# A change to a kernel

A Trainium2 kernel in Tile. Each change is traced through the code before it is run; then its result is given, and at the end why.

## The inputs

From the reference program:

~~~python
D_MODEL = 1024
BATCH = 1
SEQ = 256
DEPTH = 2
N_EVEN = (DEPTH + 1) // 2
N_ODD = DEPTH // 2
N_SUB = 3
D_FF = 2816
EPS = 1e-6
POOL_WINDOWS = (2, 4, 8, 16)
POOL_GROUPS = len(POOL_WINDOWS)
POOL_WIDTH = D_MODEL // 2
POOL_GROUP_DIM = POOL_WIDTH // POOL_GROUPS
DIFF_HEADS = 4
DIFF_HEAD_DIM = 64
DIFF_V_DIM = 2 * DIFF_HEAD_DIM
DIFF_QK_WIDTH = DIFF_HEADS * 2 * DIFF_HEAD_DIM
DIFF_WIDTH = DIFF_HEADS * DIFF_V_DIM
Q_BLOCK = 128
EVEN_IN = POOL_WIDTH + 2 * DIFF_QK_WIDTH + DIFF_WIDTH
EVEN_MIX = POOL_WIDTH + DIFF_WIDTH
MLSTM_HEADS = 4
MLSTM_QK_DIM = 128
MLSTM_V_DIM = 256
MLSTM_CHUNK = 128
MLSTM_QK_WIDTH = MLSTM_HEADS * MLSTM_QK_DIM
MLSTM_V_WIDTH = MLSTM_HEADS * MLSTM_V_DIM
ODD_IN = 2 * MLSTM_QK_WIDTH + 2 * MLSTM_V_WIDTH + 2 * MLSTM_HEADS
ODD_MIX = MLSTM_V_WIDTH
kernel_name = "hybrid_pool_diffattn_mlstm_macaron_adaln"
~~~

The reference program's inputs, by name, type and shape:

~~~text
x: float32 [1, 256, 1024]
c: float32 [1, 1024]
w_mod: float32 [2, 1024, 9216]
b_mod: float32 [2, 9216]
norm_g: float32 [2, 3, 1024]
w_ffn_gate: float32 [2, 2, 1024, 2816]
w_ffn_up: float32 [2, 2, 1024, 2816]
w_ffn_down: float32 [2, 2, 2816, 1024]
w_in_even: float32 [1, 1024, 2048]
w_pool: float32 [1, 4, 128, 128]
pool_scale: float32 [1, 512]
diff_lambda: float32 [1, 4, 64]
diff_subln_g: float32 [1, 128]
w_out_even: float32 [1, 1024, 1024]
w_in_odd: float32 [1, 1024, 3080]
b_gates_odd: float32 [1, 2, 4]
mlstm_norm_g: float32 [1, 1024]
w_out_odd: float32 [1, 1024, 1024]
final_g: float32 [1024]
~~~

## The kernel

This version passes the check below.

~~~python
from contextlib import ExitStack
import concourse.bass as bass
import concourse.tile as tile
from concourse import mybir
from concourse.masks import make_identity
from concourse._compat import with_exitstack
F32 = mybir.dt.float32
F32R = mybir.dt.float32r
AF = mybir.ActivationFunctionType
ALU = mybir.AluOpType
AX = mybir.AxisListType
P = 128
D = 1024
T = 256
KT = D // P
FF = 2816
NF = FF // P
DEPTH = 2
NSUB = 3
EPS = 1e-6
NEG = -1.0e30
CHUNK_UNITS = 16
HALF_UNITS = 8
WINDOWS = (2, 4, 8, 16)
LAMBDA_INIT = 0.2
NH = 4
XC = T + 2
def _blocks(text):
    return [(v[0], int(v[1])) for v in text.split()]
EVEN_IN_ORDER = _blocks("q0 k0 v0 q1 k1 v1 q2 k2 v2 q3 k3 v3 u3 u2 u1 u0")
EVEN_OFF = {"u": 0, "q": 4, "k": 8, "v": 12}
EVEN_OUT_K = (4, 5, 6, 3, 2, 7, 1, 0)
ODD_IN_ORDER = _blocks("k0 q0 v0 v1 k1 q1 v2 v3 k2 q2 v4 v5 k3 q3 v6 v7 o0 o1 o2 o3 o4 o5 o6 o7")
ODD_OFF = {"q": 0, "k": 4, "v": 8, "o": 16}
NSTART = 8
NEARLY = 4
CONST_BASE = 16512
RAW_PHASE, HIGH_PHASE, LOW_PHASE = 128, 448, 192
SKIP = 192
START_BLOCKS = [(f, i) for f in range(NSTART) for i in range(2)]
PACK, PACK2 = {}, {}
def _lay(d, items):
    o = 0
    for n, w in items:
        d[n] = (o, o + w)
        o += w
    return o
NPACK = _lay(PACK, (("norm_g", 48), ("final_g", 8), ("b_mod", 144), ("pool_scale", 4), ("subln_g", 1),
                    ("mlstm_g", 8), ("b_gates", 1)))
NPACK2 = _lay(PACK2, (("w_gates", 64), ("w_pool", 512), ("lam", 256)))
def sweep(blocks, ks, group=2, late=1):
    blocks, ks = list(blocks), list(ks)
    for b in blocks[:group]:
        for k in ks[:-late]:
            yield b, k
    for k in ks[-late:]:
        for b in blocks[:group]:
            yield b, k
    for b in blocks[group:]:
        for k in ks:
            yield b, k
def ffn_blocks():
    return [(f, i) for f in range(NF) for i in range(2)]
def ffn_sweep(first):
    if not first:
        yield from sweep(ffn_blocks(), range(KT))
        return
    for k in range(KT):
        for b in START_BLOCKS:
            yield b, k
    for b in ffn_blocks()[len(START_BLOCKS):]:
        for k in range(KT):
            yield b, k
def weight_units():
    units = []
    for l in range(DEPTH):
        for s in range(2):
            units += [((("gate", "up")[i], l, s), k, f) for (f, i), k in ffn_sweep(l == 0 and s == 0)]
            units += [(("down", l, s), f, n) for n, f in sweep(range(KT), range(NF))]
            if s == 1:
                continue
            if l % 2 == 0:
                units += [(("in_even", l // 2), k, EVEN_OFF[a] + i) for (a, i), k in sweep(EVEN_IN_ORDER, range(KT))]
                units += [(("out_even", l // 2), k, n) for n, k in sweep(range(KT), EVEN_OUT_K, 3, 2)]
            else:
                units += [(("in_odd", l // 2), k, ODD_OFF[a] + i) for (a, i), k in sweep(ODD_IN_ORDER, range(KT))]
                units += [(("out_odd", l // 2), k, n) for n, k in sweep(range(KT), range(KT), 4, 2)]
    return units
def mod_order():
    out = []
    for g in range(0, DEPTH * NSUB * 3, 3):
        norm = [(g + w) * KT + k for k in range(KT) for w in range(2)]
        out += norm
        if g:
            out[-2 * KT:-2 * KT] = [(g - 1) * KT + k for k in range(KT)]
    return out + [(DEPTH * NSUB * 3 - 1) * KT + k for k in range(KT)]
MOD_POINTS = ((8, 8), (41, 32), (72, 44), (104, 56), (124, 68), (145, 72))
def mod_schedule(nchunks):
    out = []
    for j in range(nchunks):
        v = 8.0 if j <= MOD_POINTS[0][0] else 72.0
        for (a, va), (b, vb) in zip(MOD_POINTS, MOD_POINTS[1:]):
            if a < j <= b:
                v = va + (vb - va) * (j - a) / (b - a)
        out.append(int(v + 1e-9))
    return out
@with_exitstack
def trunk_kernel(ctx: ExitStack, tc: tile.TileContext, xT, crow, pack, pack2, wst, mst, outT):
    nc = tc.nc
    nchunks = wst.shape[0]
    const = ctx.enter_context(tc.tile_pool(name="const", bufs=1))
    raw_pool = ctx.enter_context(tc.tile_pool(name="raw", bufs=5))
    wh_pool = ctx.enter_context(tc.tile_pool(name="wh", bufs=4))
    wl_pool = ctx.enter_context(tc.tile_pool(name="wl", bufs=4))
    tmp = ctx.enter_context(tc.tile_pool(name="tmp", bufs=2))
    small = ctx.enter_context(tc.tile_pool(name="small", bufs=2))
    skip = ctx.enter_context(tc.tile_pool(name="skip", bufs=1))
    hids = [ctx.enter_context(tc.tile_pool(name="hid0", bufs=23))]
    skip2 = ctx.enter_context(tc.tile_pool(name="skip2", bufs=1))
    hids.append(ctx.enter_context(tc.tile_pool(name="hid1", bufs=23)))
    ps_one = ctx.enter_context(tc.tile_pool(name="ps_one", bufs=8, space=bass.MemoryType.PSUM))
    uid = [0]
    def nm(s):
        uid[0] += 1
        return f"{s}_{uid[0]}"
    def one():
        return ps_one.tile([P, 512], F32, tag="one", name=nm("one"))
    turn = [0]
    def slot(dt=F32, i=None):
        if i is None:
            i = turn[0] = 1 - turn[0]
        return hids[i].tile([P, T], dt, tag="hid", name=nm("hid"))
    def slots():
        return slot(F32R, 0), slot(F32R, 1)
    def scol(n, w=1, bufs=None):
        kw = {} if bufs is None else {"bufs": bufs}
        return small.tile([P, w], F32, tag=n, name=nm(n), **kw)
    at = [CONST_BASE]
    def fixed(name, w, dt=F32, shape=None):
        at[0] += -(-w * 4 // 32) * 32
        return const.tile(shape or [P, w], dt, name=name)
    def fill(pool, w, name):
        if w:
            pool.tile([P, w // 4], F32, name=name)
    def up_to(phase, mod):
        w = (phase - at[0]) % mod
        at[0] += w
        fill(const, w, nm("fill"))
    modc, xh, xl = [], [], []
    for i in range(2 * KT):
        if i % 2 == 0:
            up_to(RAW_PHASE, 256)
        if i == KT:
            up_to(RAW_PHASE + 256, 512)
        (xh if i < KT else xl).append(fixed(f"x{i}", XC, F32R))
        if i % 2 == 1 and len(modc) < DEPTH * NSUB * 3:
            modc += [fixed(f"mod{len(modc) + j}", KT) for j in range(6)]
    mhalf = fixed("mhalf", 2)
    wgh = fixed("wgh", 64, F32R)
    up_to(HIGH_PHASE, 512)
    xs = [[fixed(f"xs{k}", T, F32R)] for k in range(KT)]
    wgl = fixed("wgl", 64, F32R)
    up_to(LOW_PHASE, 512)
    for k in range(KT):
        xs[k].append(fixed(f"xs{k}l", T, F32R))
    pk = fixed("pk", NPACK)
    pk2 = fixed("pk2", NPACK2)
    cact = fixed("cact", D)
    xa = fixed("xa", KT * T, shape=[P, KT, T])
    x = [xa[:, k, :] for k in range(KT)]
    rext = fixed("rext", XC)
    ident = fixed("ident", P)
    ones = fixed("ones", P)
    gc, hg = fixed("gc", 1), fixed("hg", KT)
    ghalf = fixed("ghalf", DEPTH * NSUB * 3 * KT)
    mask2 = fixed("mask2", P, F32R)
    identr = fixed("identr", P, F32R)
    maskT = fixed("maskT", P)
    tri = fixed("tri", P)
    band = fixed("band", len(WINDOWS) * 3 * P, shape=[P, len(WINDOWS), 3 * P])
    up_to(0, 512)
    fill(skip, SKIP, "skip")
    fill(skip2, (LOW_PHASE - HIGH_PHASE) % 512, "skip2")
    def pcol(n, i=0, w=1):
        if n in PACK:
            return pk[:, PACK[n][0] + i:PACK[n][0] + i + w]
        return pk2[:, PACK2[n][0] + i:PACK2[n][0] + i + w]
    cr = raw_pool.tile([P, 2048], F32, tag="raw", name="cr")[0:1, 0:D]
    nc.scalar.dma_start(cr, crow)
    nc.scalar.dma_start(pk, pack)
    for k in range(0, KT, 4):
        nc.sync.dma_start(xa[:, k:k + 4, :], xT[:, k:k + 4, :])
    nc.vector.memset(ones, 1.0)
    onesr = xs[KT - 1][1]
    nc.vector.tensor_copy(onesr, ones[:, 0:1].broadcast_to([P, T]))
    junk = scol("junk", 1)
    nc.scalar.activation(junk, ones[:, 0:1], AF.Silu)
    warm = one()
    def warm_up(n):
        for _ in range(n):
            tc.keep_in_program_order(nc.tensor.matmul(warm[:, 0:T], lhsT=onesr[:, 0:P], rhs=onesr, start=True,
                                                         stop=True))
    for i in range(2):
        ps = one()
        nc.tensor.matmul(ps, lhsT=ones[0:1, :], rhs=cr[:, i * 512:(i + 1) * 512], start=True, stop=True)
        nc.scalar.activation(cact[:, i * 512:(i + 1) * 512], ps, AF.Silu)
    nc.vector.memset(mhalf, -0.5)
    nc.vector.memset(rext[:, T:XC], 1.0)
    make_identity(nc, ident)
    def constants():
        m3 = tmp.tile([P, 2, 3 * P], F32, tag="sc", name="m3")[:, 0, 0:P]
        g = nc.gpsimd
        def band_mask(w, lo, n, b):
            m = band[:, b, lo:lo + n]
            yield lambda: g.affine_select(out=m, in_=m, pattern=[[1, n]], compare_op=ALU.is_ge, fill=0.0,
                                          base=0, channel_multiplier=-1)
            yield lambda: g.affine_select(out=m, in_=m, pattern=[[-1, n]], compare_op=ALU.is_ge, fill=0.0,
                                          base=w - 1, channel_multiplier=1)
            yield lambda: g.tensor_tensor(out=m[:, 0:P], in0=m[:, 0:P], in1=ident, op=ALU.subtract)
        yield lambda: g.memset(m3, 0.0)
        yield lambda: g.affine_select(out=m3, in_=m3, pattern=[[-1, P]], compare_op=ALU.is_ge, fill=NEG, base=0,
                                      channel_multiplier=1)
        yield lambda: g.tensor_copy(mask2, m3)
        yield lambda: g.tensor_copy(identr, ident)
        yield lambda: g.memset(maskT, 0.0)
        yield lambda: g.affine_select(out=maskT, in_=maskT, pattern=[[1, P]], compare_op=ALU.is_ge,
                                      fill=NEG, base=0, channel_multiplier=-1)
        yield lambda: g.memset(tri, 1.0)
        yield lambda: g.affine_select(out=tri, in_=tri, pattern=[[1, P]], compare_op=ALU.is_ge,
                                      fill=0.0, base=0, channel_multiplier=-1)
        for b, w in enumerate(WINDOWS):
            yield lambda: g.memset(band[:, b, :], 1.0 / w)
            for t in range(w - 1):
                yield lambda: g.memset(band[:, b, t:t + 1], 1.0 / (t + 1))
            for lo, n in ((0, T), (T, P)):
                yield from band_mask(w, lo, n, b)
    def constants_lane(behind):
        for i, piece in enumerate(constants()):
            with tc.issue_after(behind):
                piece()
            if i % 2:
                yield 4
        nc.sync.dma_start(pk2, pack2)
        yield 64
        nc.gpsimd.tensor_copy(wgh, pcol("w_gates", 0, 64))
        nc.gpsimd.tensor_tensor(out=wgl, in0=pcol("w_gates", 0, 64), in1=wgh.bitcast(F32), op=ALU.subtract)
    mod_sched = mod_schedule(nchunks)
    mods = mod_order()
    mod_done = [0]
    mod_wait = []
    def mod_chunk(parts=1):
        m = mod_done[0]
        mod_done[0] += 1
        r = raw_pool.tile([P, 2048], F32, tag="raw", name=nm("rawm"))
        w = 2048 // parts
        for i in range(parts):
            nc.sync.dma_start(r[:, i * w:(i + 1) * w], mst[m][:, i * w:(i + 1) * w])
        mod_wait.append((m, r))
    def mod_column(n):
        g = n // KT
        if g % 3 == 2 and (g // 3) % NSUB != 1:
            return 0.5, ghalf[:, n:n + 1]
        return 1.0, pcol("b_mod", n)
    def mod_sums(keep, sums=None):
        while len(mod_wait) > keep:
            m, r = mod_wait[0]
            if sums is None:
                mod_wait.pop(0)
            for i in range(2) if sums is None else range(sums):
                n = mods[2 * m + i]
                if n in mod_ready:
                    continue
                ri = r[:, i * D:(i + 1) * D]
                factor, first = mod_column(n)
                nc.vector.tensor_tensor_reduce(
                    out=ri, in0=ri, in1=cact, scale=factor, scalar=first,
                    op0=ALU.mult, op1=ALU.add, accum_out=modc[n // KT][:, n % KT:n % KT + 1])
                mod_ready[n] = True
            if sums is not None:
                return
    mod_ready = {}
    def mod_step(fresh):
        if mod_wait and mods[2 * mod_wait[0][0]] in mod_ready:
            mod_sums(len(mod_wait) - 1)
        elif mod_wait and fresh:
            mod_sums(0, 1)
    whs, wls, raws = {}, {}, {}
    loaded, split_done, unit_next = [0], [0], [0]
    look = [2]
    def load_half(i):
        c, sl = i // 2, slice((i % 2) * 1024, (i % 2 + 1) * 1024)
        if i % 2 == 0:
            raws[c] = raw_pool.tile([P, 2048], F32, tag="raw", name=nm("raww"))
            loaded[0] = c + 1
        nc.sync.dma_start(raws[c][:, sl], wst[c][:, sl])
    def high(i):
        whs[i] = wh_pool.tile([P, 1024], F32R, tag="wh", name=nm("wh"))
        nc.scalar.activation(whs[i], raws[i // 2][:, (i % 2) * 1024:(i % 2 + 1) * 1024], AF.Copy)
    def split_to(h):
        while split_done[0] <= min(h, 2 * nchunks - 1):
            i = split_done[0]
            split_done[0] += 1
            c = i // 2
            if loaded[0] <= c:
                while mod_done[0] < mod_sched[c]:
                    mod_chunk()
                raws[c] = raw_pool.tile([P, 2048], F32, tag="raw", name=nm("raww"))
                nc.sync.dma_start(raws[c], wst[c])
                loaded[0] = c + 1
            src = raws[c][:, (i % 2) * 1024:(i % 2 + 1) * 1024]
            if i not in whs:
                high(i)
            wls[i] = wl_pool.tile([P, 1024], F32R, tag="wl", name=nm("wl"))
            ins = nc.vector.tensor_tensor(out=wls[i], in0=src, in1=whs[i].bitcast(F32), op=ALU.subtract)
            with tc.issue_after(ins.ins):
                mod_step(i % 2 == 1)
    lanes = []
    def step(lane):
        try:
            lane[1] = unit_next[0] + next(lane[0])
        except StopIteration:
            lanes.remove(lane)
    def spawn(gen):
        lanes.append([gen, unit_next[0]])
        step(lanes[-1])
    def tick():
        for lane in list(lanes):
            if lane in lanes and lane[1] <= unit_next[0]:
                step(lane)
    def run_until(cond):
        while not cond():
            assert lanes
            for lane in list(lanes):
                if lane in lanes:
                    step(lane)
    def unit():
        u = unit_next[0]
        h = u // HALF_UNITS
        split_to(h + look[0])
        tick()
        unit_next[0] += 1
        sl = slice((u % HALF_UNITS) * P, (u % HALF_UNITS + 1) * P)
        return whs[h][:, sl], wls[h][:, sl]
    def mm3(out, r, start, stop, skip=False):
        wh, wl = unit()
        rh, rl = r
        nc.tensor.matmul(out, lhsT=wh, rhs=rh, start=start, stop=False, skip_group_check=skip)
        nc.tensor.matmul(out, lhsT=wl, rhs=rh, start=False, stop=False, skip_group_check=skip)
        nc.tensor.matmul(out, lhsT=wh, rhs=rl, start=False, stop=stop, skip_group_check=skip)
    def gemm(order, ks, rhs, out, done, early=()):
        ks = list(ks)
        for b, k in order:
            r = (xh[k], xl[k]) if b in early else rhs(k)
            mm3(out(b), r, k == ks[0], k == ks[-1])
            if k == ks[-1]:
                done(b)
    def need_mod(g, k0=0, k1=KT):
        while not all(g * KT + k in mod_ready for k in range(k0, k1)):
            mod_sums(len(mod_wait) - 1)
    A_cols = {}
    def mod_cols(l, s, k):
        if (l, s) not in A_cols:
            A_cols[(l, s)] = scol("acol", KT)
        g = (l * NSUB + s) * 3
        for w in range(2):
            need_mod(g + w, k, k + 1)
        a = A_cols[(l, s)][:, k:k + 1]
        nc.vector.scalar_tensor_tensor(out=a, in0=modc[g + 1][:, k:k + 1], scalar=1.0,
                                       in1=pcol("norm_g", (l * NSUB + s) * KT + k), op0=ALU.add, op1=ALU.mult)
        return a, modc[g][:, k:k + 1]
    stat = {}
    def square(k, eng, alone=False):
        if k == 0:
            stat["acc"], stat["sq"] = tmp.tile([P, XC], F32, tag="acc", name=nm("acc"))[:, 0:T], None
            nc.scalar.activation(stat["acc"], x[k], AF.Square)
            return
        sq = tmp.tile([P, T], F32, tag="sq", name=nm("sq"))
        nc.scalar.activation(sq, x[k], AF.Square)
        if alone:
            stat["sq"] = sq
        else:
            eng.tensor_tensor(out=stat["acc"], in0=stat["acc"], in1=sq, op=ALU.add)
    def prep_x(k, key):
        ak, bk = mod_cols(*key, k)
        bk = bk.broadcast_to([P, 2])
        nc.scalar.activation(xh[k][:, 0:T], x[k], AF.Copy, scale=ak)
        nc.vector.scalar_tensor_tensor(out=xl[k][:, 0:T], in0=x[k], scalar=ak, in1=xh[k][:, 0:T].bitcast(F32),
                                       op0=ALU.mult, op1=ALU.subtract)
        nc.vector.tensor_copy(xh[k][:, T:XC], bk)
        nc.vector.tensor_tensor(out=xl[k][:, T:XC], in0=bk, in1=xh[k][:, T:XC].bitcast(F32), op=ALU.subtract)
    def rstd_cols(ss, n, width, tag):
        v = scol(tag + "v", width)
        nc.vector.tensor_scalar(out=v, in0=ss, scalar1=1.0 / n, scalar2=EPS, op0=ALU.mult, op1=ALU.add)
        r = scol(tag + "r", width)
        nc.gpsimd.tensor_tensor(out=r, in0=v, in1=mhalf[:, 0:width], op=ALU.pow)
        return r
    def stats_sum():
        ps = one()
        for i in range(2):
            sl = slice(i * P, (i + 1) * P)
            parts = [v for v in (stat["acc"], stat["sq"]) if v is not None]
            for j, v in enumerate(parts):
                nc.tensor.matmul(ps[:, i:i + 1], lhsT=v[:, sl], rhs=ones[:, 0:1], start=j == 0,
                                 stop=j == len(parts) - 1)
        r = rstd_cols(ps[:, 0:2], D, 2, "n")
        stat["rcol"] = r
    def stats_bcast():
        ps = one()
        for i in range(2):
            nc.tensor.matmul(ps[:, i * P:(i + 1) * P], lhsT=stat["rcol"][:, i:i + 1].broadcast_to([P, P]), rhs=ident,
                             start=True, stop=True)
        return ps[:, 0:T]
    ready = {"stats": False, "wait": [], "x": -1}
    def stats_lane(wait, key, then=None):
        yield wait
        stats_sum()
        yield 7
        ps = stats_bcast()
        nc.scalar.activation(rext[:, 0:T], ps, AF.Copy)
        ready["stats"] = True
        for f in ready["wait"]:
            f()
        ready["wait"] = []
        if then is not None:
            then()
        shift = modc[(key[0] * NSUB + key[1]) * 3]
        for k in range(KT):
            yield 4
            norm_x(k, rext[:, 0:T], A_cols[key][:, k:k + 1], shift[:, k:k + 1], xs[k])
            ready["x"] = k
    def norm_x(k, r, a, b, to):
        xn = tmp.tile([P, T], F32, tag="sq", name=nm("xn"))
        nc.vector.scalar_tensor_tensor(out=xn, in0=x[k], scalar=a, in1=r, op0=ALU.mult, op1=ALU.mult)
        nc.scalar.activation(to[0], xn, AF.Identity, bias=b)
        nc.vector.scalar_tensor_tensor(out=to[1], in0=xn, scalar=b, in1=to[0].bitcast(F32),
                                       op0=ALU.add, op1=ALU.subtract)
    def normed(k):
        run_until(lambda: ready["x"] >= k)
        return xs[k]
    def after_stats(f):
        if ready["stats"]:
            f()
        else:
            ready["wait"].append(f)
    def residual(l, s, n, ps, nxt):
        nc.vector.scalar_tensor_tensor(out=x[n], in0=ps, scalar=modc[(l * NSUB + s) * 3 + 2][:, n:n + 1], in1=x[n],
                                       op0=ALU.mult, op1=ALU.add)
        if nxt is not None:
            prep_x(n, nxt)
            square(n, nc.gpsimd)
        else:
            square(n, nc.gpsimd, n == KT - 1)
            nc.scalar.activation(fin[:, n, :], x[n], AF.Copy, scale=pcol("final_g", n))
    def to_x(l, s, order, ks, rhs, nxt):
        outs = {}
        def out(n):
            if n not in outs:
                outs[n] = one()
            return outs[n][:, 0:T]
        def done(n):
            if n == 0:
                need_mod((l * NSUB + s) * 3 + 2)
            residual(l, s, n, outs.pop(n)[:, 0:T], nxt)
        gemm(order, ks, rhs, out, done)
    def swiglu(f, hs, gate, bias_g, up, bias_u):
        sg = tmp.tile([P, T], F32, tag="sg", name=nm("sg"))
        nc.scalar.activation(sg, gate, AF.Silu, bias=bias_g)
        h = tmp.tile([P, XC], F32, tag="h", name=nm("h"))[:, 0:T]
        nc.vector.scalar_tensor_tensor(out=h, in0=up, scalar=bias_u, in1=sg, op0=ALU.add, op1=ALU.mult)
        hh, hl = slots()
        nc.scalar.activation(hh[:, 0:T], h, AF.Copy)
        nc.gpsimd.tensor_tensor(out=hl[:, 0:T], in0=h, in1=hh[:, 0:T].bitcast(F32), op=ALU.subtract)
        hs[f] = (hh[:, 0:T], hl[:, 0:T])
    def ffn(l, s, nxt):
        hs, ts = {}, {}
        early = [b for b in ffn_blocks() if b[0] < NEARLY]
        def done(b):
            f, i = b
            if i == 0:
                return
            if b not in early:
                g, u = (ts.pop((f, i))[:, 0:T] for i in range(2))
                swiglu(f, hs, g, 0.0, u, 0.0)
                return
            def evac():
                t = tmp.tile([P, 2, XC], F32, tag="t", name=nm("t"))
                for i in range(2):
                    nc.vector.tensor_tensor(out=t[:, i, :], in0=ts.pop((f, i))[:, 0:XC], in1=rext, op=ALU.mult)
                swiglu(f, hs, t[:, 0, 0:T], t[:, 0, T:T + 1], t[:, 1, 0:T], t[:, 1, T:T + 1])
            after_stats(evac)
        def out(b):
            if b not in ts:
                ts[b] = one()
            return ts[b][:, 0:XC] if b in early else ts[b][:, 0:T]
        ready["stats"], ready["x"] = False, -1
        spawn(stats_lane(15, (l, s)))
        gemm(ffn_sweep(False), range(KT), normed, out, done, early)
        to_x(l, s, sweep(range(KT), range(NF)), range(NF), lambda f: hs[f], nxt)
    def first_ffn(nxt):
        hs, ts, xn = {}, {}, []
        mod_chunk(2)
        for i in range(2):
            load_half(i)
        acc, sq = [slot()[:, 0:T] for _ in range(2)], [slot()[:, 0:T] for _ in range(KT)]
        for k in range(KT):
            to = acc[0] if k == 0 else acc[1] if k == 4 else sq[k]
            if k in (2, 3, 5, 6, 7):
                nc.scalar.activation(to, x[k], AF.Square)
            else:
                nc.vector.tensor_tensor(out=to, in0=x[k], in1=x[k], op=ALU.mult)
            if k % 4:
                last = nc.vector.tensor_tensor(out=acc[k // 4], in0=acc[k // 4], in1=to, op=ALU.add)
                tc.keep_in_program_order(last)
        warm_up(8)
        pss = one()
        for j, v in enumerate(acc):
            for i in range(2):
                tc.keep_in_program_order(
                    nc.tensor.matmul(pss[:, i:i + 1], lhsT=v[:, i * P:(i + 1) * P], rhs=ones[:, 0:1],
                                     start=j == 0 and i == 0, stop=j == 1, skip_group_check=True))
            warm_up((2, 7)[j])
        v = scol("nv", 2)
        with tc.issue_after(last.ins):
            mod_sums(0, 1)
        nv = nc.vector.tensor_scalar(out=v, in0=pss[:, 0:2], scalar1=1.0 / D, scalar2=EPS, op0=ALU.mult, op1=ALU.add)
        tc.keep_in_program_order(nv)
        stat["rcol"] = scol("nr", 2)
        pw = nc.gpsimd.tensor_tensor(out=stat["rcol"], in0=v, in1=mhalf, op=ALU.pow)
        after = nc.vector.tensor_copy(scol("after", 2), stat["rcol"])
        tc.keep_in_program_order(after)
        with tc.issue_after(after.ins):
            mod_sums(0)
        psb = stats_bcast()
        warm_up(4)
        def bank(f):
            if f not in ts:
                ts[f] = one()
            return ts[f]
        def out(b):
            f, i = b
            return bank(f)[:, i * T:(i + 1) * T]
        def done(b):
            f, i = b
            if i == 1:
                t = ts.pop(f)
                swiglu(f, hs, t[:, 0:T], 0.0, t[:, T:2 * T], 0.0)
        order = list(ffn_sweep(True))
        nb = len(START_BLOCKS)
        nh = 2
        look[0] = 0
        for k in range(KT):
            if k:
                mod_chunk()
                mod_sums(0)
            while nh * HALF_UNITS < (k + 1) * nb:
                load_half(nh)
                nh += 1
            a, b = mod_cols(0, 0, k)
            xn.append(slot()[:, 0:T])
            if k == 0:
                for i in range(2):
                    high(i)
            xi = nc.vector.scalar_tensor_tensor(out=xn[k], in0=x[k], scalar=a, in1=psb if k == 0 else rext[:, 0:T],
                                                op0=ALU.mult, op1=ALU.mult)
            xc = nc.scalar.activation(xs[k][0], xn[k], AF.Identity, bias=b)
            if k == 0:
                tc.keep_in_program_order(xc)
                tc.keep_in_program_order(nc.scalar.activation(rext[:, 0:T], psb, AF.Copy))
                with tc.issue_after(xi.ins):
                    split_to(1)
            nc.vector.scalar_tensor_tensor(out=xs[k][1], in0=xn[k], scalar=b, in1=xs[k][0].bitcast(F32),
                                           op0=ALU.add, op1=ALU.subtract)
            split_to(((k + 1) * nb - 1) // HALF_UNITS)
            if k == 0:
                ws = [(out(b), unit(), b) for b, _ in order[0:nb]]
                for j in range(3):
                    for o, (wh, wl), b in ws:
                        tc.keep_in_program_order(
                            nc.tensor.matmul(o, lhsT=wl if j == 1 else wh, rhs=xs[0][j // 2],
                                             start=j == 0 and b[1] == 0, stop=False, skip_group_check=True))
                spawn(constants_lane(pw.ins))
                continue
            for b, _ in order[k * nb:(k + 1) * nb]:
                mm3(out(b), xs[k], False, k == KT - 1, True)
                if k == KT - 1:
                    done(b)
        look[0] = 2
        with tc.issue_after(xi.ins):
            nc.vector.tensor_scalar(out=ghalf, in0=pcol("b_mod", 0, 144), scalar1=0.5, scalar2=None, op0=ALU.mult)
            nc.vector.tensor_scalar(out=gc, in0=pcol("subln_g"), scalar1=1.0 - LAMBDA_INIT, scalar2=None, op0=ALU.mult)
            nc.vector.tensor_scalar(out=hg, in0=pcol("mlstm_g", 0, 8), scalar1=0.5, scalar2=None, op0=ALU.mult)
        gemm(order[KT * nb:], range(KT), lambda k: xs[k], out, done)
        to_x(0, 0, sweep(range(KT), range(NF)), range(NF), lambda f: hs[f], nxt)
    def split_y(src, col):
        yh, yl = slots()
        nc.scalar.activation(yh[:, 0:T], src, AF.Copy, scale=col)
        nc.vector.scalar_tensor_tensor(out=yl[:, 0:T], in0=src, scalar=col, in1=yh[:, 0:T].bitcast(F32),
                                       op0=ALU.mult, op1=ALU.subtract)
        return yh[:, 0:T], yl[:, 0:T]
    def in_proj(key, blocks, then, done):
        outs = {}
        early = blocks[:2 * NEARLY]
        def out(b):
            if b not in outs:
                outs[b] = one()
            return outs[b][:, 0:XC] if b in early else outs[b][:, 0:T]
        def evac(b):
            t = tmp.tile([P, XC], F32, tag="h", name=nm("ti"))
            nc.vector.tensor_tensor(out=t, in0=outs.pop(b)[:, 0:XC], in1=rext, op=ALU.mult)
            done(b, t[:, 0:T], t[:, T:T + 1])
        def landed(b):
            if b in early:
                after_stats(lambda: evac(b))
            else:
                done(b, outs.pop(b)[:, 0:T], 0.0)
        ready["stats"], ready["x"] = False, -1
        spawn(stats_lane(15, key, then))
        gemm(sweep(blocks, range(KT)), range(KT), normed, out, landed, early)
    def keep(src, bias):
        p = slot()
        nc.scalar.activation(p[:, 0:T], src, AF.Identity, bias=bias)
        return p
    def even_mixer(l, nxt):
        lamc = scol("lamc", 4)
        parts, vT, ys = {}, {}, {}
        def scalars():
            for i in range(2):
                la = pcol("lam", 128 * i, 64)
                nc.vector.tensor_tensor_reduce(
                    out=la, in0=la, in1=pcol("lam", 128 * i + 64, 64), scale=1.0, scalar=0.0,
                    op0=ALU.mult, op1=ALU.add, accum_out=lamc[:, i:i + 1])
            nc.scalar.activation(lamc[:, 0:2], lamc[:, 0:2], AF.Exp)
            nc.vector.tensor_tensor(out=lamc[:, 2:3], in0=lamc[:, 1:2], in1=lamc[:, 0:1], op=ALU.subtract)
            nc.vector.tensor_scalar(out=lamc[:, 3:4], in0=lamc[:, 2:3], scalar1=LAMBDA_INIT, scalar2=None,
                                    op0=ALU.subtract)
        def head(h):
            yield 8
            q, kk = parts.pop(("q", h)), parts.pop(("k", h))
            pp = [one(), one()]
            for c in range(2):
                rows = slice(64 * c, 64 * c + 64)
                nc.tensor.matmul(pp[c][:, 0:4 * P].rearrange("p (a b) -> p a b", b=2 * P)[:, :, 0:P], lhsT=identr,
                                 rhs=mask2.rearrange("p (a b) -> p a b", a=1).broadcast_to([P, 2, P]), start=True,
                                 stop=False, skip_group_check=True)
                nc.tensor.matmul(pp[c][:, 0:P], lhsT=q[rows, 0:P], rhs=kk[rows, 0:P], start=False, stop=True,
                                 skip_group_check=True)
                nc.tensor.matmul(pp[c][:, P:3 * P], lhsT=q[rows, P:T], rhs=kk[rows, 0:T], start=False, stop=True,
                                 skip_group_check=True)
            sc = tmp.tile([P, 2, 3 * P], F32, tag="sc", name=nm("sc"))
            cols = (slice(0, P), slice(P, 3 * P))
            mx, nb, sm, r = (small.tile([P, 2, 2], F32, tag=n, name=nm(n)) for n in ("mx", "nb", "sm", "rs"))
            for i in range(2):
                for c in range(2):
                    nc.vector.tensor_reduce(out=mx[:, i, c:c + 1], in_=pp[c][:, cols[i]], axis=AX.X, op=ALU.max)
            nc.vector.tensor_scalar(out=nb, in0=mx, scalar1=-0.125, scalar2=None, op0=ALU.mult)
            for i in range(2):
                for c in range(2):
                    nc.scalar.activation(sc[:, c, cols[i]], pp[c][:, cols[i]], AF.Exp, bias=nb[:, i, c:c + 1],
                                         scale=0.125, accum_out=sm[:, i, c:c + 1])
            nc.vector.reciprocal(r, sm)
            r1 = scol("r1", 2)
            nc.vector.tensor_scalar(out=r1, in0=r[:, :, 1], scalar1=lamc[:, 3:4], scalar2=None, op0=ALU.mult)
            for i in range(2):
                nc.scalar.activation(sc[:, 0, cols[i]], sc[:, 0, cols[i]], AF.Copy, scale=r[:, i, 0:1])
                nc.vector.scalar_tensor_tensor(out=sc[:, 0, cols[i]], in0=sc[:, 1, cols[i]], scalar=r1[:, i:i + 1],
                                               in1=sc[:, 0, cols[i]], op0=ALU.mult, op1=ALU.add)
            yield 28
            pt = one()
            for j in range(3):
                nc.tensor.transpose(out=pt[:, j * P:(j + 1) * P], in_=sc[:, 0, j * P:(j + 1) * P], identity=ident)
            aT = tmp.tile([P, 3 * P], F32, tag="aT", name=nm("aT"), bufs=3)
            nc.scalar.activation(aT, pt[:, 0:3 * P], AF.Copy)
            yield 12
            while h not in vT:
                yield 1
            po = one()
            nc.tensor.matmul(po[:, 0:P], lhsT=aT[:, 0:P], rhs=vT[h][:, 0:P], start=True, stop=True)
            nc.tensor.matmul(po[:, P:T], lhsT=aT[:, P:2 * P], rhs=vT[h][:, 0:P], start=True, stop=False)
            nc.tensor.matmul(po[:, P:T], lhsT=aT[:, 2 * P:3 * P], rhs=vT[h][:, P:T], start=False, stop=True)
            ss = scol("ss", 2)
            oq = slot()
            for i in range(2):
                sl = slice(i * P, (i + 1) * P)
                nc.scalar.activation(oq[:, sl], po[:, sl], AF.Square, accum_out=ss[:, i:i + 1])
            rr = rstd_cols(ss, P, 2, "h")
            for i in range(2):
                sl = slice(i * P, (i + 1) * P)
                nc.scalar.activation(oq[:, sl], po[:, sl], AF.Copy, scale=rr[:, i:i + 1])
            yield 12
            py = one()
            for i in range(2):
                sl = slice(i * P, (i + 1) * P)
                nc.tensor.transpose(out=py[:, sl], in_=oq[:, sl], identity=ident)
            ys[4 + h] = split_y(py[:, 0:T], gc)
        def turn_v(i):
            yield 12
            p = parts.pop(("v", i))
            pt = one()
            for j in range(2):
                nc.tensor.transpose(out=pt[:, j * P:(j + 1) * P], in_=p[:, j * P:(j + 1) * P], identity=ident)
            v = slot()
            nc.scalar.activation(v[:, 0:T], pt[:, 0:T], AF.Copy)
            yield 9
            vT[i] = v
        def pool_group(g, src, bias):
            u = keep(src, bias)
            yield 16
            pz = one()
            for i in range(2):
                sl = slice(i * P, (i + 1) * P)
                nc.tensor.matmul(pz[:, sl], lhsT=u[:, sl], rhs=pcol("w_pool", g * P, P), start=True, stop=True)
            z = slot()
            nc.scalar.activation(z[:, 0:T], pz[:, 0:T], AF.Copy)
            yield 18
            ps = one()
            nc.tensor.matmul(ps[:, 0:P], lhsT=z[:, 0:P], rhs=band[:, g, 0:P], start=True, stop=True)
            nc.tensor.matmul(ps[:, P:T], lhsT=z[:, 0:P], rhs=band[:, g, P:T], start=True, stop=False)
            nc.tensor.matmul(ps[:, P:T], lhsT=z[:, P:T], rhs=band[:, g, T:3 * P], start=False, stop=True)
            ys[g] = split_y(ps[:, 0:T], pcol("pool_scale", g))
        def done(blk, src, bias):
            kind, i = blk
            if kind == "u":
                spawn(pool_group(i, src, bias))
                return
            parts[blk] = keep(src, bias)
            if kind == "v":
                spawn(turn_v(i))
            if kind == "k":
                spawn(head(i))
        def rhs(k):
            run_until(lambda: k in ys)
            return ys[k]
        in_proj((l, 1), EVEN_IN_ORDER, scalars, done)
        to_x(l, 1, sweep(range(KT), EVEN_OUT_K, 3, 2), EVEN_OUT_K, rhs, nxt)
    def odd_mixer(l, nxt):
        st = {"ready": False, "dw": {}, "qw": {}}
        QS = 128.0 ** -0.5
        parts, ST, kTw, qp, hnT, ys = {}, {}, {}, {}, {}, {}
        def new(n):
            return small.tile([P, 2, 4], F32, tag=n, name=nm(n))
        def gates():
            yield 1
            pg = one()
            for k in range(KT):
                sl = slice(8 * k, 8 * k + 8)
                nc.tensor.matmul(pg[0:8, 0:XC], lhsT=wgh[:, sl], rhs=xh[k], start=k == 0, stop=False)
                nc.tensor.matmul(pg[0:8, 0:XC], lhsT=wgh[:, sl], rhs=xl[k], start=False, stop=False)
                nc.tensor.matmul(pg[0:8, 0:XC], lhsT=wgl[:, sl], rhs=xh[k], start=False, stop=k == KT - 1)
            gr = tmp.tile([P, XC], F32, tag="acc", name=nm("gr"))
            gb = small.tile([8, 1], F32, tag="gb", name=nm("gb"))
            nc.vector.tensor_tensor(out=gr[0:8, :], in0=pg[0:8, 0:XC], in1=rext[0:8, :], op=ALU.mult)
            nc.vector.tensor_tensor(out=gb, in0=gr[0:8, T:T + 1], in1=pcol("b_gates")[0:8, :], op=ALU.add)
            nc.scalar.activation(gr[0:8, 0:T], gr[0:8, 0:T], AF.Identity, bias=gb)
            yield 5
            pgt = one()
            for c in range(2):
                nc.tensor.transpose(out=pgt[:, 8 * c:8 * c + 8], in_=gr[0:8, c * P:(c + 1) * P],
                                    identity=ident[0:8, 0:8])
            g = small.tile([P, 2, 8], F32, tag="gt", name=nm("gt"))
            nc.vector.tensor_copy(g.rearrange("p a b -> p (a b)"), pgt[:, 0:16])
            f = g[:, :, 4:8]
            ab, e, u, d, ln, lf = (new(n) for n in ("ab", "e", "u", "d", "ln", "lf"))
            nc.scalar.activation(ab, f, AF.Abs)
            nc.scalar.activation(e, ab, AF.Exp, scale=-1.0)
            nc.vector.tensor_scalar(out=u, in0=e, scalar1=1.0, scalar2=None, op0=ALU.add)
            nc.scalar.activation(ln, u, AF.Ln)
            nc.vector.scalar_tensor_tensor(out=d, in0=u, scalar=-1.0, in1=e, op0=ALU.add, op1=ALU.subtract)
            nc.vector.reciprocal(u, u)
            nc.vector.tensor_tensor(out=d, in0=d, in1=u, op=ALU.mult)
            nc.vector.tensor_tensor(out=ln, in0=ln, in1=d, op=ALU.subtract)
            nc.vector.scalar_tensor_tensor(out=lf, in0=f, scalar=0.0, in1=ln, op0=ALU.min, op1=ALU.subtract)
            yield 24
            pc = one()
            nc.tensor.matmul(pc[:, 0:8], lhsT=tri, rhs=lf.rearrange("p a b -> p (a b)"), start=True, stop=True)
            b, col = new("bb"), new("col")
            nc.vector.tensor_copy(b.rearrange("p a b -> p (a b)"), pc[:, 0:8])
            nc.vector.tensor_tensor(out=col, in0=g[:, :, 0:4], in1=b, op=ALU.subtract)
            yield 5
            pr = one()
            for c in range(2):
                nc.tensor.transpose(out=pr[0:4, c * P:(c + 1) * P], in_=col[:, c, :], identity=ident)
                nc.tensor.transpose(out=pr[0:4, T + c * P:T + (c + 1) * P], in_=b[:, c, :], identity=ident)
            rw = tmp.tile([P, 2, XC], F32, tag="t", name=nm("rw")).rearrange("p a b -> p (a b)")[0:4, 0:512]
            nc.vector.tensor_copy(rw, pr[0:4, :])
            mr = small.tile([4, T], F32, tag="mr", name=nm("mr"), bufs=1)
            mp = small.tile([4, 1], F32, tag="mp", name=nm("mp"))
            zr = small.tile([4, P], F32, tag="zr", name=nm("zr"), bufs=1)
            nc.vector.memset(zr, NEG)
            nc.vector.tensor_tensor_scan(out=mr[:, 0:P], data0=rw[:, 0:P], data1=zr, initial=0.0,
                                         op0=ALU.max, op1=ALU.max)
            nc.vector.tensor_tensor(out=mp, in0=rw[:, T + P - 1:T + P], in1=mr[:, P - 1:P], op=ALU.add)
            nc.vector.tensor_tensor_scan(out=mr[:, P:T], data0=rw[:, P:T], data1=zr, initial=mp,
                                         op0=ALU.max, op1=ALU.max)
            dg = small.tile([4, 2, 4], F32, tag="dg4", name=nm("dg4"))
            nc.vector.tensor_scalar(out=dg[:, 0, :], in0=ident[0:4, 0:4], scalar1=mp, scalar2=None, op0=ALU.mult)
            nc.vector.tensor_scalar(out=dg[:, 1, :], in0=ident[0:4, 0:4], scalar1=mr[:, P - 1:P], scalar2=None,
                                    op0=ALU.mult)
            yield 14
            pm = one()
            nc.tensor.matmul(pm[:, 0:8], lhsT=ones[0:4, :], rhs=dg.rearrange("p a b -> p (a b)"),
                             start=True, stop=True)
            for c in range(2):
                nc.tensor.transpose(out=pm[:, 8 + 4 * c:12 + 4 * c], in_=mr[:, c * P:(c + 1) * P],
                                    identity=ident[0:4, 0:4])
            mc = small.tile([P, 4, 4], F32, tag="mc", name=nm("mc"))
            nc.vector.tensor_copy(mc.rearrange("p a b -> p (a b)"), pm[:, 0:16])
            thr, wc = new("thr"), scol("wc", 4)
            nc.vector.tensor_tensor(out=thr, in0=b, in1=mc[:, 2:4, :], op=ALU.add)
            nc.scalar.activation(thr, thr, AF.Exp, scale=-1.0)
            nc.vector.tensor_tensor(out=wc, in0=col[:, 0, :], in1=mc[:, 1, :], op=ALU.subtract)
            nc.scalar.activation(wc, wc, AF.Exp)
            nc.vector.tensor_scalar(out=wc, in0=wc, scalar1=QS, scalar2=None, op0=ALU.mult)
            for h in range(NH):
                pb4 = one()
                nc.tensor.matmul(pb4[:, 0:T], lhsT=ident[0:4, h:h + 1].broadcast_to([4, P]), rhs=mr,
                                 start=True, stop=True)
                dw, qw = slot(), slot()
                for c in range(2):
                    sl = slice(c * P, (c + 1) * P)
                    nc.vector.tensor_tensor(out=dw[:, sl], in0=maskT, in1=pb4[:, sl], op=ALU.subtract)
                    nc.scalar.activation(dw[:, sl], dw[:, sl], AF.Exp, bias=col[:, c, h:h + 1])
                nc.scalar.activation(qw[:, 0:P], pb4[:, P:T], AF.Exp, bias=mc[:, 0, h:h + 1], scale=-1.0)
                st["dw"][h], st["qw"][h] = dw, qw
                yield 6
            st["thr"], st["wc"], st["ready"] = thr, wc, True
        def head_qk(h):
            yield 10
            while not st["ready"]:
                yield 1
            yield 4 * h
            q, kk = parts.pop(("q", h)), parts.pop(("k", h))
            pq = one()
            ps, pt = pq[:, 0:T], pq[:, T:2 * T]
            for c in range(2):
                sl = slice(c * P, (c + 1) * P)
                nc.tensor.matmul(ps[:, sl], lhsT=kk[:, sl], rhs=q[:, sl], start=True, stop=True)
            s = slot()
            nc.vector.scalar_tensor_tensor(out=s[:, 0:T], in0=ps[:, 0:T], scalar=QS, in1=st["dw"].pop(h)[:, 0:T],
                                           op0=ALU.mult, op1=ALU.mult)
            nc.tensor.transpose(out=pt[:, 0:P], in_=kk[:, 0:P], identity=ident)
            kw, qw = slot(), slot()
            nc.scalar.activation(kw[:, 0:P], pt[:, 0:P], AF.Copy, scale=st["wc"][:, h:h + 1])
            nc.vector.tensor_tensor(out=qw[:, 0:P], in0=q[:, P:T], in1=st["qw"].pop(h)[:, 0:P], op=ALU.mult)
            yield 6
            ST[h], kTw[h], qp[h] = s, kw, qw
        def head_v(h):
            yield 9
            va = tmp.tile([P, 2, XC], F32, tag="t", name=nm("va"))
            pt = one().rearrange("p (a b) -> p a b", a=2)
            for c in range(2):
                for j in range(2):
                    nc.tensor.transpose(out=pt[:, c, j * P:(j + 1) * P],
                                        in_=parts[("v", 2 * h + j)][:, c * P:(c + 1) * P], identity=ident)
            nc.scalar.activation(va[:, :, 0:T], pt[:, :, 0:T], AF.Copy)
            nc.vector.memset(va[:, :, T:T + 1], 1.0)
            yield 6
            while h not in ST:
                yield 1
            NV = T + 1
            pc = one()
            nc.tensor.matmul(pc[:, 0:NV], lhsT=kTw[h][:, 0:P], rhs=va[:, 0, 0:NV], start=True, stop=True)
            cp = tmp.tile([P, XC], F32, tag="acc", name=nm("cp"))
            nc.scalar.activation(cp[:, 0:NV], pc[:, 0:NV], AF.Copy)
            yield 8
            num = [one(), one()]
            nc.tensor.matmul(num[0][:, 0:NV], lhsT=ST[h][:, 0:P], rhs=va[:, 0, 0:NV], start=True, stop=True)
            nc.tensor.matmul(num[1][:, 0:NV], lhsT=ST[h][:, P:T], rhs=va[:, 1, 0:NV], start=True, stop=False)
            nc.tensor.matmul(num[1][:, 0:NV], lhsT=qp[h][:, 0:P], rhs=cp[:, 0:NV], start=False, stop=True)
            r, ss = scol("dr", 2), scol("dss", 2)
            hq = [slot(), slot()]
            for c in range(2):
                nc.scalar.activation(r[:, c:c + 1], num[c][:, T:NV], AF.Abs)
            nc.vector.tensor_tensor(out=r, in0=r, in1=st["thr"][:, :, h], op=ALU.max)
            nc.vector.reciprocal(r, r)
            for c in range(2):
                nc.scalar.activation(hq[c][:, 0:T], num[c][:, 0:T], AF.Square, scale=r[:, c:c + 1],
                                     accum_out=ss[:, c:c + 1])
            rr = rstd_cols(ss, T, 2, "h")
            nc.vector.tensor_tensor(out=rr, in0=rr, in1=r, op=ALU.mult)
            for c in range(2):
                nc.scalar.activation(hq[c][:, 0:T], num[c][:, 0:T], AF.Copy, scale=rr[:, c:c + 1])
            yield 26
            pt = one().rearrange("p (a b) -> p a b", a=2)
            for j in range(2):
                for c in range(2):
                    nc.tensor.transpose(out=pt[:, j, c * P:(c + 1) * P], in_=hq[c][:, j * P:(j + 1) * P],
                                        identity=ident)
            for j in range(2):
                hn = slot()
                nc.scalar.activation(hn[:, 0:T], pt[:, j, 0:T], AF.Copy, scale=hg[:, 2 * h + j:2 * h + j + 1])
                hnT[2 * h + j] = hn
        def done(blk, src, bias):
            kind, i = blk
            if kind == "o":
                th = slot()
                nc.scalar.activation(th[:, 0:T], src, AF.Tanh, scale=0.5)
                spawn(gate_h(i, th))
                return
            parts[blk] = keep(src, bias)
            if kind == "q":
                spawn(head_qk(i))
            if kind == "v" and i % 2 == 1:
                spawn(head_v(i // 2))
        def gate_h(i, th):
            while i not in hnT:
                yield 1
            y = slot()[:, 0:T]
            nc.vector.scalar_tensor_tensor(out=y, in0=th[:, 0:T], scalar=1.0, in1=hnT[i][:, 0:T],
                                           op0=ALU.add, op1=ALU.mult)
            yh, yl = slots()
            nc.scalar.activation(yh[:, 0:T], y, AF.Copy)
            nc.vector.tensor_tensor(out=yl[:, 0:T], in0=y, in1=yh[:, 0:T].bitcast(F32), op=ALU.subtract)
            ys[i] = (yh[:, 0:T], yl[:, 0:T])
        def rhs(k):
            run_until(lambda: k in ys)
            return ys[k]
        in_proj((l, 1), ODD_IN_ORDER, lambda: spawn(gates()), done)
        to_x(l, 1, sweep(range(KT), range(KT), 4, 2), range(KT), rhs, nxt)
    fin = None
    for l in range(DEPTH):
        if l == 0:
            first_ffn((l, 1))
        else:
            ffn(l, 0, (l, 1))
        if l % 2 == 0:
            even_mixer(l, (l, 2))
        else:
            odd_mixer(l, (l, 2))
        last = l + 1 == DEPTH
        if last:
            fin = raw_pool.tile([P, KT, T], F32, tag="raw", name="fin")
        ffn(l, 2, None if last else (l + 1, 0))
    warm = one()
    def warm_end(n):
        for _ in range(n):
            tc.keep_in_program_order(nc.tensor.matmul(warm[:, 0:T], lhsT=xs[0][0][:, 0:P], rhs=xs[1][0], start=True,
                                                      stop=True))
    pss = one()
    for j, v in enumerate((stat["acc"], stat["sq"])):
        for i in range(2):
            tc.keep_in_program_order(
                nc.tensor.matmul(pss[:, i:i + 1], lhsT=v[:, i * P:(i + 1) * P], rhs=ones[:, 0:1],
                                 start=j == 0 and i == 0, stop=j == 1, skip_group_check=True))
        warm_end((6, 9)[j])
    stat["rcol"] = rstd_cols(pss[:, 0:2], D, 2, "n")
    ps = stats_bcast().rearrange("p (a t) -> p a t", a=1)
    nc.scalar.activation(rext[:, 0:T], ps[:, 0, :], AF.Copy)
    rb = rext[:, 0:T].rearrange("p (a t) -> p a t", a=1)
    for eng, src, k, w in ((nc.vector, ps, 0, 1), (nc.gpsimd, rb, 6, 2), (nc.vector, ps, 1, 2), (nc.vector, ps, 3, 2),
                           (nc.vector, ps, 5, 1)):
        eng.tensor_tensor(out=fin[:, k:k + w, :], in0=src.broadcast_to([P, w, T]), in1=fin[:, k:k + w, :], op=ALU.mult)
        nc.sync.dma_start(outT[:, k:k + w, :], fin[:, k:k + w, :])
def kernel(**inputs):
    import numpy as np
    import concourse.bacc as _bacc
    import concourse.tile as _tile
    from concourse.bass_utils import run_bass_kernel_spmd as _run
    a = {k: np.asarray(v) for k, v in inputs.items()}
    mats = {}
    for l in range(DEPTH):
        for s in range(2):
            mats[("gate", l, s)] = a["w_ffn_gate"][l, s]
            mats[("up", l, s)] = a["w_ffn_up"][l, s]
            mats[("down", l, s)] = a["w_ffn_down"][l, s]
    mats[("in_even", 0)] = a["w_in_even"][0]
    mats[("out_even", 0)] = a["w_out_even"][0]
    mats[("in_odd", 0)] = a["w_in_odd"][0]
    mats[("out_odd", 0)] = a["w_out_odd"][0]
    units = weight_units()
    nchunks = -(-len(units) // CHUNK_UNITS)
    wst = np.zeros((nchunks, P, CHUNK_UNITS, P), np.float32)
    for u, (m, r, c) in enumerate(units):
        wst[u // CHUNK_UNITS, :, u % CHUNK_UNITS, :] = mats[m][r * P:(r + 1) * P, c * P:(c + 1) * P]
    wst = wst.reshape(nchunks, P, CHUNK_UNITS * P)
    wm = a["w_mod"].transpose(0, 2, 1).reshape(DEPTH * 9 * KT, P, D)[mod_order()]
    mst = np.ascontiguousarray(wm.reshape(-1, 2, P, D).transpose(0, 2, 1, 3)).reshape(-1, P, 2 * D)
    def cols(v):
        return np.ascontiguousarray(v.reshape(-1, P).T)
    pack, pack2 = np.zeros((P, NPACK), np.float32), np.zeros((P, NPACK2), np.float32)
    def put(n, v):
        to, at = (pack, PACK[n]) if n in PACK else (pack2, PACK2[n])
        to[:, at[0]:at[1]] = v
    put("norm_g", cols(a["norm_g"]))
    put("final_g", cols(a["final_g"]))
    put("b_mod", cols(a["b_mod"]))
    put("pool_scale", cols(a["pool_scale"]))
    put("subln_g", cols(a["diff_subln_g"]))
    put("mlstm_g", cols(a["mlstm_norm_g"]))
    pack[:8, PACK["b_gates"][0]] = a["b_gates_odd"].reshape(8)
    put("w_gates", a["w_in_odd"][0][:, 3072:3080].reshape(KT, P, 8).transpose(1, 0, 2).reshape(P, 64))
    put("w_pool", a["w_pool"][0].transpose(1, 0, 2).reshape(P, 512))
    put("lam", np.broadcast_to(a["diff_lambda"].reshape(1, 256), (P, 256)))
    arrays = {
        "xT": np.ascontiguousarray(a["x"][0].T.reshape(KT, P, T).transpose(1, 0, 2)),
        "crow": np.ascontiguousarray(a["c"].reshape(1, D)),
        "pack": pack, "pack2": pack2, "wst": wst, "mst": mst,
    }
    nc = _bacc.Bacc("TRN2", target_bir_lowering=False, num_devices=1)
    args = [nc.dram_tensor(n, v.shape, F32, kind="ExternalInput").ap() for n, v in arrays.items()]
    args.append(nc.dram_tensor("outT", (P, KT, T), F32, kind="ExternalOutput").ap())
    with _tile.TileContext(nc) as tc:
        trunk_kernel(tc, *args)
    r = _run(nc, [arrays], core_ids=[0])
    o = np.asarray(r.results[0]["outT"])
    return np.ascontiguousarray(o.transpose(1, 0, 2).reshape(D, T).T).reshape(1, T, D)
~~~

## The check

Each version is built for the chip and then run in the instruction-level simulator with its race detector on. The run must end, and the outputs must be finite and agree with the reference within bounds. A version can fail by a data race, a semaphore race, a deadlock, NaN or inf, wrong values, a read of memory that it has not written, or a refusal by the build. The simulator fills memory that was never written with NaN and refuses most reads of bytes that still belong to an earlier tile. Tile gives a tile its slot at its first write; tiles of one tag take their slots in the order in which the code first writes them, while other ready work may be reordered; a deadlock over slots is found when the kernel is built.

## Change 1, to the kernel above

~~~diff
--- before.py
+++ after.py
@@ -94,7 +94,7 @@
         if g:
             out[-2 * KT:-2 * KT] = [(g - 1) * KT + k for k in range(KT)]
     return out + [(DEPTH * NSUB * 3 - 1) * KT + k for k in range(KT)]
-MOD_POINTS = ((8, 8), (41, 32), (72, 44), (104, 56), (124, 68), (145, 72))
+MOD_POINTS = ((8, 8), (41, 32), (72, 45), (111, 63), (124, 68), (145, 72))
 def mod_schedule(nchunks):
     out = []
     for j in range(nchunks):
@@ -234,16 +234,17 @@
                 yield lambda: g.memset(band[:, b, t:t + 1], 1.0 / (t + 1))
             for lo, n in ((0, T), (T, P)):
                 yield from band_mask(w, lo, n, b)
-    def constants_lane(behind):
-        for i, piece in enumerate(constants()):
-            with tc.issue_after(behind):
+    def all_constants():
+        nc.sync.dma_start(pk2, pack2)
+        yield from constants()
+        yield lambda: nc.gpsimd.tensor_copy(wgh, pcol("w_gates", 0, 64))
+        yield lambda: nc.gpsimd.tensor_tensor(out=wgl, in0=pcol("w_gates", 0, 64), in1=wgh.bitcast(F32),
+                                              op=ALU.subtract)
+    pieces = all_constants()
+    def some_constants(behind, n=5):
+        with tc.issue_after(behind):
+            for _, piece in zip(range(n), pieces):
                 piece()
-            if i % 2:
-                yield 4
-        nc.sync.dma_start(pk2, pack2)
-        yield 64
-        nc.gpsimd.tensor_copy(wgh, pcol("w_gates", 0, 64))
-        nc.gpsimd.tensor_tensor(out=wgl, in0=pcol("w_gates", 0, 64), in1=wgh.bitcast(F32), op=ALU.subtract)
     mod_sched = mod_schedule(nchunks)
     mods = mod_order()
     mod_done = [0]
@@ -469,8 +470,9 @@
         nc.vector.scalar_tensor_tensor(out=h, in0=up, scalar=bias_u, in1=sg, op0=ALU.add, op1=ALU.mult)
         hh, hl = slots()
         nc.scalar.activation(hh[:, 0:T], h, AF.Copy)
-        nc.gpsimd.tensor_tensor(out=hl[:, 0:T], in0=h, in1=hh[:, 0:T].bitcast(F32), op=ALU.subtract)
+        low = nc.gpsimd.tensor_tensor(out=hl[:, 0:T], in0=h, in1=hh[:, 0:T].bitcast(F32), op=ALU.subtract)
         hs[f] = (hh[:, 0:T], hl[:, 0:T])
+        return low
     def ffn(l, s, nxt):
         hs, ts = {}, {}
         early = [b for b in ffn_blocks() if b[0] < NEARLY]
@@ -543,7 +545,9 @@
             f, i = b
             if i == 1:
                 t = ts.pop(f)
-                swiglu(f, hs, t[:, 0:T], 0.0, t[:, T:2 * T], 0.0)
+                low = swiglu(f, hs, t[:, 0:T], 0.0, t[:, T:2 * T], 0.0)
+                if f >= NSTART:
+                    some_constants(low.ins)
         order = list(ffn_sweep(True))
         nb = len(START_BLOCKS)
         nh = 2
@@ -578,7 +582,6 @@
                         tc.keep_in_program_order(
                             nc.tensor.matmul(o, lhsT=wl if j == 1 else wh, rhs=xs[0][j // 2],
                                              start=j == 0 and b[1] == 0, stop=False, skip_group_check=True))
-                spawn(constants_lane(pw.ins))
                 continue
             for b, _ in order[k * nb:(k + 1) * nb]:
                 mm3(out(b), xs[k], False, k == KT - 1, True)
~~~

### Trace

1. The diff, hunk by hunk.
 - `MOD_POINTS`: two knots move, `(72, 44)` to `(72, 45)` and `(104, 56)` to `(111, 63)`. This alters when `mod_chunk` takes a `raw` slot (tag `raw`, 5 bufs).
 - `constants_lane` becomes `all_constants`, one generator `pieces`, and `some_constants(behind, n=5)`. It touches `pk2`, `mask2`, `identr`, `maskT`, `tri`, `band`, `wgh`, `wgl` and the `tmp` tile `m3` (tag `sc`).
 - `swiglu` names its GpSimd subtract `low` and returns it.
 - `done` in `first_ffn` calls `some_constants(low.ins)` for `f >= NSTART`.
 - `spawn(constants_lane(pw.ins))` goes away.

2. Schedule values. There are 2560 weight units: four FFNs of 352 + 176, plus 128 + 64 and 192 + 64. That gives 160 chunks. For `j <= 8` the value stays 8, and up to j = 41 nothing changes. At j = 72 it goes from 44 to 45. At j = 104 the old value is 56 and the new one is 45 + 18·32/39 = 59.8, so 59. At j = 111 the old is 60 and the new 63. At 124 both give 68, and the tail to 72 at 145 is the same. The new count is never below the old one, and it never passes 72, which equals 144 columns / 2.

3. Could `need_mod` call `mod_sums(len(mod_wait) - 1)` with an empty list and index `mod_wait[0]`? That requires a column to be loaded later than before. By step 2 every column is loaded at the same chunk or an earlier one, so this hunk makes no such call starve.

4. Could more modulation tiles fill the five `raw` slots and cycle? The new slopes are 13/31 = 0.42, 18/39 = 0.46 and 5/13 = 0.38 per chunk. The unchanged first segment is 24/33 = 0.73, so the moved segments are less dense than that. `while mod_done[0] < mod_sched[c]: mod_chunk()` therefore makes at most one tile per weight chunk.
 Consumption: at odd half `mod_step(True)` runs `mod_sums(0, 1)`, and at the next even half the first branch of `mod_step` finishes the tile. A tile loaded at chunk c is done at half 2c + 2, which needs only raw tile c + 1. Between them lie at most the tile itself, weights c, perhaps one more modulation tile, and weights c + 1: four tiles in five slots. The sum does not wait on any tile beyond those, so no slot cycle forms.

5. `ghalf` before its write? `mod_column` reads `ghalf` for gate group 2, which `mod_order` places after the first 16 columns, in chunks 8 to 11. The start loop calls `mod_chunk` 1 + 7 = 8 times, so it covers chunks 0 to 7 only. `ghalf` is written after that loop, before the following `gemm`. The value 8 for small j is unaltered, which closes this.

6. Does every constant get built? `constants()` yields 8 pieces: `m3` memset, select, `mask2`, `identr`, two for `maskT`, two for `tri`. For each window there are 1 + (w − 1) + 6 pieces, that is 8, 10, 14 and 22, for 54. With the two gate pieces the total is 64. Calls come for f = 8 to 21, 14 calls of 5, or 70. After f = 19 (12 calls) 60 pieces are done, and f = 20 issues the last 4. The call at f = 21 finds the generator empty and `zip` ends quietly.

7. Does `zip(range(n), pieces)` lose a piece at each boundary? `range` is the first argument, so it is exhausted before `pieces` is advanced a sixth time. No piece is swallowed; the reversed order would have dropped one per call.

8. Late binding in the lambdas. The pieces capture `b`, `w`, `t`, `m`, `n`, `lo` of suspended frames. `piece()` runs in the loop body before `zip` asks for the next one, so each name still holds its value, also across calls: between calls the generator rests after a piece that has already run.

9. First trip, f = 8. The first `next` runs `nc.sync.dma_start(pk2, pack2)` and then allocates `m3`, both inside `issue_after(low.ins)`. `low` is on GpSimd, so the edge falls on GpSimd instructions only; the sync DMA is not held. Five pieces follow: `m3` memset, select, `mask2`, `identr`, `maskT` memset. The reads of `m3` end in this trip, so its `sc` slot is free for the heads, two of which share the tag.
 Middle trip, f = 14: pieces 31 to 35, inside the windows' `band` writes, each a GpSimd op on SBUF, with `ident` written earlier by `make_identity`.
 Last working trip, f = 20: two band pieces, then `wgh` and `wgl`. Both read `pk2`, whose DMA is traced twelve trips earlier, so Tile places the wait on its completion.

10. Readers against writers. Outside the constant pieces themselves, `mask2`, `identr`, `band`, `lam` and `w_pool` are first read in `even_mixer`; `tri`, `maskT`, `wgh` and `wgl` in `odd_mixer`. Both are traced after `first_ffn` returns, so every write precedes its read in trace order and the read-after-write waits are generated. `scalars` overwrites part of `pk2` (`lam`) later still, disjoint from `w_gates`.

11. GpSimd chains such as select after memset on the same `m`: the Trainium skill states that consecutive Pool instructions are no barrier between its cores, and a cross-core read needs a semaphore wait. These pieces each keep element p on partition p, and Tile tracks the dependency as well. Operands are all SBUF, so no PSUM rule is met; `h`, `hh` and `hl` in `low` are SBUF too.

12. Could the NoSync edge make a cycle? Pieces wait for `low` of their f. `low` waits for `h`, `hh` and a `hid` slot, none of which any constant piece supplies. The next `low` may sit behind pieces in the FIFO, but those pieces need `low` of an earlier f, earlier pieces, `ident`, the `pk2` DMA, or a first-use `sc` slot. No backward wait exists; the cost is delay.

13. The removed lane. Between `first_ffn` and `in_proj` the `lanes` list is now empty. `tick` iterates over an empty list harmlessly. `run_until` asserts `lanes`, but its first use is `normed`, after `spawn(stats_lane(15, key, then))`. Later, `ys` waits are fed by `head`, `pool_group` and `gate_h` lanes, which live until their entry is set. `pw` is unused now, and its instruction is still read by `after`.

14. Weighing. No fault was found. The riskiest new access is the read of `pk2` and the late writes of `wgh` and `wgl`, closed by 64 pieces fitting in 70 places and by the DMA being traced at f = 8. The raw pool is next, closed by slopes under one half. The forecast is a pass.

Verdict before the run: it passes the check (chance of passing: 94 in 100).

### Result

The version passed the check. It also gave the right result on a Trainium2 chip.

## Why change 1 passed

A near version read memory that it had not written, or went out of bounds:

~~~text
RuntimeError: Attempt to read data for sbuf tensor band_161 (id: 73) accessed memory that's uninitialized
~~~

From that version to this one:

~~~diff
--- before.py
+++ after.py
@@ -235,17 +235,15 @@
             for lo, n in ((0, T), (T, P)):
                 yield from band_mask(w, lo, n, b)
-    pieces = []
+    def all_constants():
+        nc.sync.dma_start(pk2, pack2)
+        yield from constants()
+        yield lambda: nc.gpsimd.tensor_copy(wgh, pcol("w_gates", 0, 64))
+        yield lambda: nc.gpsimd.tensor_tensor(out=wgl, in0=pcol("w_gates", 0, 64), in1=wgh.bitcast(F32),
+                                              op=ALU.subtract)
+    pieces = all_constants()
     def some_constants(behind, n=5):
-        if not pieces:
-            nc.sync.dma_start(pk2, pack2)
-            pieces.extend(constants())
-            pieces.append(lambda: nc.gpsimd.tensor_copy(wgh, pcol("w_gates", 0, 64)))
-            pieces.append(lambda: nc.gpsimd.tensor_tensor(out=wgl, in0=pcol("w_gates", 0, 64), in1=wgh.bitcast(F32),
-                                                          op=ALU.subtract))
-            pieces.append(None)
         with tc.issue_after(behind):
-            for _ in range(n):
-                if pieces[0] is not None:
-                    pieces.pop(0)()
+            for _, piece in zip(range(n), pieces):
+                piece()
     mod_sched = mod_schedule(nchunks)
     mods = mod_order()
~~~

The most fragile place is late binding in `constants()`: `yield lambda: g.memset(band[:, b, :], 1.0 / w)` looks up `b` and `w` when called, not when yielded. `for _, piece in zip(range(n), pieces): piece()` runs each lambda while its generator is suspended at that same yield, so the names still hold its values. `range(n)` comes first in `zip`, so a call ends without drawing an extra piece.

The near version exhausted the generator first with `pieces.extend(constants())`. By then the loop variables had their final values, `b` = 3 and `w` = 16, so every window's memsets wrote the last band. `band_mask` makes a fresh frame for each call, so its `m` still named bands 0, 1 and 2. The first `affine_select` on band 0 therefore read memory never written. The message says `band` was uninitialised; it names no instruction, so that select is the likely first reader. The rule is Python's closure rule, taken from the code. The remaining risks close too: 64 pieces fit in 14 calls of 5, and the new schedule is never below the old one.

The trace in hindsight. The forecast was right. Step 8 decided it: it asks about late binding and closes it with "`piece()` runs in the loop body before `zip` asks for the next one", which is what the near version lacked. Step 7 supports it with the order of the `zip` arguments. Recounted: 2560 units, 160 chunks, 59 at j = 104, 64 pieces and 70 places all hold. Two details of the trace are wrong, though neither bears on the verdict: step 8 lists `lo` among the captured names, but no lambda uses it (only the slice that makes `m` does), and step 9 says that two of the heads share the tag `sc`, but all four do, over two slots. Step 14 ranks the `pk2` read and the `wgh` and `wgl` writes as riskiest; the near run shows that the `band` memsets were the easier place to break. The passing run settles the doubts over `raw` slots in step 4 and over a cycle in step 12 for the build and simulator, and the correct result on the chip covers the version run there.

To carry over. When a change defers lambdas yielded by a generator, check whether each is called before the generator advances. If they are collected first, names from the finished frame hold their last values, while helper frames made anew for each call keep theirs.
